# Attention scores issued in groups of up to three steps over three PSUM banks, with the gate projection confined to one bank

A Trainium2 kernel in raw Bass, reviewed for correctness before it was run.

## The reference

~~~python
import jax, jax.numpy as jnp
from jax import lax
import numpy as np
D_MODEL = 1024
BATCH = 1
SEQ = 512
DEPTH = 1
HEAD_DIM = 64
MOBA_HEADS = 8
MOBA_BLOCK = 256
MOBA_TOPK = 3
SWA_Q_HEADS = 8
SWA_KV_HEADS = 2
SWA_WINDOW = 128
N_REL_BUCKETS = 32
REL_MAX_DISTANCE = 2048
D_FF = 4 * D_MODEL
Q_CHUNK = 128
NORM_EPS = 1e-6
MOBA_WIDTH = MOBA_HEADS * HEAD_DIM
SWA_Q_WIDTH = SWA_Q_HEADS * HEAD_DIM
SWA_KV_WIDTH = SWA_KV_HEADS * HEAD_DIM
N_ATTN_HEADS = MOBA_HEADS + SWA_Q_HEADS
IN_WIDTH = 3 * MOBA_WIDTH + SWA_Q_WIDTH + 2 * SWA_KV_WIDTH + 2 * D_MODEL
kernel_name = "hybrid_moba_swa_gated_block"
def rms_norm(x, g):
    xf = x.astype(jnp.float32)
    y = xf * lax.rsqrt(jnp.mean(xf * xf, axis=-1, keepdims=True) + NORM_EPS)
    return (y * g.astype(jnp.float32)).astype(x.dtype)
def rel_bucket(dist):
    n = jnp.maximum(dist, 0)
    exact = N_REL_BUCKETS // 2
    nf = jnp.maximum(n, 1).astype(jnp.float32)
    large = exact + (jnp.log(nf / exact) / np.float32(np.log(REL_MAX_DISTANCE / exact))
                     * (N_REL_BUCKETS - exact)).astype(jnp.int32)
    large = jnp.minimum(large, N_REL_BUCKETS - 1)
    return jnp.where(n < exact, n, large)
def moba_attention(q, k, v, bias_table):
    B, H, S, hd = q.shape
    nb = -(-S // MOBA_BLOCK)
    pad = nb * MOBA_BLOCK - S
    kp = jnp.pad(k, ((0, 0), (0, 0), (0, pad), (0, 0)))
    vp = jnp.pad(v, ((0, 0), (0, 0), (0, pad), (0, 0)))
    kb = kp.reshape(B, H, nb, MOBA_BLOCK, hd)
    vb = vp.reshape(B, H, nb, MOBA_BLOCK, hd)
    kmean = jnp.mean(kb.astype(jnp.float32), axis=3)
    gate = jnp.einsum('bhsd,bhnd->bhsn', q.astype(jnp.float32), kmean)
    qblk = jnp.arange(S) // MOBA_BLOCK
    past = jnp.arange(nb)[None, :] < qblk[:, None]
    gate = jnp.where(past[None, None], gate, -jnp.inf)
    n_sel = min(MOBA_TOPK, nb)
    _, sel = lax.top_k(gate, n_sel)
    sel_valid = sel < qblk[None, None, :, None]
    scale = HEAD_DIM ** -0.5
    n_chunks = S // Q_CHUNK
    q_c = q.reshape(B, H, n_chunks, Q_CHUNK, hd).transpose(2, 0, 1, 3, 4)
    sel_c = sel.reshape(B, H, n_chunks, Q_CHUNK, n_sel).transpose(2, 0, 1, 3, 4)
    val_c = sel_valid.reshape(B, H, n_chunks, Q_CHUNK, n_sel).transpose(2, 0, 1, 3, 4)
    b_ix = jnp.arange(B)[:, None, None, None]
    h_ix = jnp.arange(H)[None, :, None, None]
    h5 = jnp.arange(H)[None, :, None, None, None]
    offs = jnp.arange(MOBA_BLOCK)
    bias_t = bias_table.T.astype(jnp.float32)
    n_past = n_sel * MOBA_BLOCK
    def chunk(args):
        c, qc, sc, vc = args
        qpos = c * Q_CHUNK + jnp.arange(Q_CHUNK)
        kg = kb[b_ix, h_ix, sc]
        vg = vb[b_ix, h_ix, sc]
        lp = jnp.einsum('bhqd,bhqnkd->bhqnk', qc, kg).astype(jnp.float32) * scale
        kpos_p = sc[..., None] * MOBA_BLOCK + offs
        lp = lp + bias_t[h5, rel_bucket(qpos[None, None, :, None, None] - kpos_p)]
        lp = jnp.where(vc[..., None], lp, -jnp.inf)
        ob = (c * Q_CHUNK) // MOBA_BLOCK
        ko = lax.dynamic_index_in_dim(kb, ob, axis=2, keepdims=False)
        vo = lax.dynamic_index_in_dim(vb, ob, axis=2, keepdims=False)
        lo = jnp.einsum('bhqd,bhkd->bhqk', qc, ko).astype(jnp.float32) * scale
        d_o = qpos[:, None] - (ob * MOBA_BLOCK + offs)[None, :]
        lo = lo + bias_t[:, rel_bucket(d_o)][None]
        lo = jnp.where((d_o >= 0)[None, None], lo, -jnp.inf)
        logits = jnp.concatenate([lp.reshape(B, H, Q_CHUNK, n_past), lo], axis=-1)
        p = jax.nn.softmax(logits, axis=-1)
        out = (jnp.einsum('bhqk,bhqkd->bhqd', p[..., :n_past].astype(vg.dtype),
                          vg.reshape(B, H, Q_CHUNK, n_past, hd))
               + jnp.einsum('bhqk,bhkd->bhqd', p[..., n_past:].astype(vo.dtype), vo))
        return out.astype(q.dtype)
    outs = lax.map(chunk, (jnp.arange(n_chunks), q_c, sel_c, val_c))
    return outs.transpose(1, 2, 0, 3, 4).reshape(B, H, S, hd)
def swa_attention(q, k, v, sinks, bias_table):
    B, HQ, S, hd = q.shape
    HKV = k.shape[1]
    G = HQ // HKV
    W = SWA_WINDOW
    nb = S // W
    qb = q.reshape(B, HKV, G, nb, W, hd)
    kb = k.reshape(B, HKV, nb, W, hd)
    vb = v.reshape(B, HKV, nb, W, hd)
    zpad = ((0, 0), (0, 0), (1, 0), (0, 0), (0, 0))
    kband = jnp.concatenate([jnp.pad(kb, zpad)[:, :, :-1], kb], axis=3)
    vband = jnp.concatenate([jnp.pad(vb, zpad)[:, :, :-1], vb], axis=3)
    scale = HEAD_DIM ** -0.5
    logits = jnp.einsum('bkgnqd,bkncd->bkgnqc', qb, kband).astype(jnp.float32) * scale
    kj = jnp.arange(2 * W) - W
    dist = jnp.arange(W)[:, None] - kj[None, :]
    bias = bias_table.T.astype(jnp.float32)[:, rel_bucket(dist)].reshape(HKV, G, 1, W, 2 * W)
    in_win = (dist >= 0) & (dist < W)
    real = (jnp.arange(nb)[:, None] * W + kj[None, :]) >= 0
    mask = in_win[None] & real[:, None, :]
    logits = jnp.where(mask, logits + bias, -jnp.inf)
    sink = jnp.broadcast_to(sinks.astype(jnp.float32).reshape(1, HKV, G, 1, 1, 1),
                            logits.shape[:-1] + (1,))
    p = jax.nn.softmax(jnp.concatenate([logits, sink], axis=-1), axis=-1)[..., :-1]
    out = jnp.einsum('bkgnqc,bkncd->bkgnqd', p.astype(vband.dtype), vband)
    return out.reshape(B, HQ, S, hd).astype(q.dtype)
def _heads(t, n):
    B, S, _ = t.shape
    return t.reshape(B, S, n, HEAD_DIM).transpose(0, 2, 1, 3)
def _merge_heads(t):
    B, H, S, hd = t.shape
    return t.transpose(0, 2, 1, 3).reshape(B, S, H * hd)
def setup_inputs(seed: int = 0) -> dict:
    key = jax.random.key(seed)
    ks = jax.random.split(key, 20)
    f32 = jnp.float32
    nrm = lambda k, shape, s: jax.random.normal(k, shape, f32) * s
    return {
        "x": nrm(ks[0], (BATCH, SEQ, D_MODEL), 1.0),
        "rel_bias": nrm(ks[1], (N_REL_BUCKETS, N_ATTN_HEADS), 0.5),
        "g_mix": 1.0 + nrm(ks[2], (DEPTH, D_MODEL), 0.02),
        "w_in": nrm(ks[3], (DEPTH, D_MODEL, IN_WIDTH), D_MODEL ** -0.5),
        "b_gate": nrm(ks[4], (DEPTH, 2 * D_MODEL), 0.02),
        "q_norm_a": 1.0 + nrm(ks[5], (DEPTH, HEAD_DIM), 0.02),
        "k_norm_a": 1.0 + nrm(ks[6], (DEPTH, HEAD_DIM), 0.02),
        "q_norm_b": 1.0 + nrm(ks[7], (DEPTH, HEAD_DIM), 0.02),
        "k_norm_b": 1.0 + nrm(ks[8], (DEPTH, HEAD_DIM), 0.02),
        "sinks": nrm(ks[9], (DEPTH, SWA_Q_HEADS), 0.5),
        "w_branch_a": nrm(ks[10], (DEPTH, MOBA_WIDTH, D_MODEL), MOBA_WIDTH ** -0.5),
        "w_branch_b": nrm(ks[11], (DEPTH, SWA_Q_WIDTH, D_MODEL), SWA_Q_WIDTH ** -0.5),
        "w_out": nrm(ks[12], (DEPTH, D_MODEL, D_MODEL), D_MODEL ** -0.5),
        "g_ffn": 1.0 + nrm(ks[13], (DEPTH, D_MODEL), 0.02),
        "w_ff1": nrm(ks[14], (DEPTH, D_MODEL, D_FF), D_MODEL ** -0.5),
        "w_ff2": nrm(ks[15], (DEPTH, D_FF, D_MODEL), D_FF ** -0.5),
    }
def reference(x, rel_bias, g_mix, w_in, b_gate, q_norm_a, k_norm_a, q_norm_b, k_norm_b,
              sinks, w_branch_a, w_branch_b, w_out, g_ffn, w_ff1, w_ff2):
    bias_a = rel_bias[:, :MOBA_HEADS]
    bias_b = rel_bias[:, MOBA_HEADS:]
    splits = np.cumsum([MOBA_WIDTH, MOBA_WIDTH, MOBA_WIDTH, SWA_Q_WIDTH,
                        SWA_KV_WIDTH, SWA_KV_WIDTH, D_MODEL]).tolist()
    for l in range(DEPTH):
        h = rms_norm(x, g_mix[l])
        proj = h @ w_in[l]
        qa, ka, va, qb, kb, vb, ga, gb = jnp.split(proj, splits, axis=-1)
        qa = rms_norm(_heads(qa, MOBA_HEADS), q_norm_a[l])
        ka = rms_norm(_heads(ka, MOBA_HEADS), k_norm_a[l])
        va = _heads(va, MOBA_HEADS)
        qb = rms_norm(_heads(qb, SWA_Q_HEADS), q_norm_b[l])
        kb = rms_norm(_heads(kb, SWA_KV_HEADS), k_norm_b[l])
        vb = _heads(vb, SWA_KV_HEADS)
        ya = _merge_heads(moba_attention(qa, ka, va, bias_a))
        yb = _merge_heads(swa_attention(qb, kb, vb, sinks[l], bias_b))
        gate_a = jax.nn.sigmoid((ga + b_gate[l, :D_MODEL]).astype(jnp.float32)).astype(x.dtype)
        gate_b = jax.nn.sigmoid((gb + b_gate[l, D_MODEL:]).astype(jnp.float32)).astype(x.dtype)
        merged = gate_a * (ya @ w_branch_a[l]) + gate_b * (yb @ w_branch_b[l])
        x = x + merged @ w_out[l]
        h2 = rms_norm(x, g_ffn[l])
        x = x + jnp.square(jax.nn.relu(h2 @ w_ff1[l])) @ w_ff2[l]
    return x
_drawn_inputs = setup_inputs
def setup_inputs(seed=0):
    import zlib
    import numpy as np
    out = dict(_drawn_inputs(seed))
    spreads = {}
    factors = {'g_mix': 8.0,
     'b_gate': 8.0,
     'q_norm_a': 8.0,
     'k_norm_a': 8.0,
     'q_norm_b': 8.0,
     'k_norm_b': 8.0,
     'sinks': 29.841,
     'g_ffn': 8.669}
    for name, (base, spread) in spreads.items():
        noise = np.random.default_rng([zlib.crc32(name.encode()), seed]).standard_normal(out[name].shape)
        drawn = base * np.exp(spread * noise) if base else spread * noise
        out[name] = __import__('jax').numpy.asarray(drawn.astype(out[name].dtype))
    for name, factor in factors.items():
        out[name] = (out[name] * factor).astype(out[name].dtype)
    return out
~~~

## The kernel before

This version passed the check below.

Parts that the change does not touch are left out, as marked.

~~~python
import numpy as np
import concourse.bass as bass
from concourse import mybir
from contextlib import ExitStack
D, S, HD, DFF = 1024, 512, 64, 4096
P = 128
KT = D // P
QT = S // P
NBUCKET, MAXDIST, WINDOW = 32, 2048, 128
EPS = 1e-6
MASK = -1e30
NH = 16
N_QKV, N_GATE, N_BRANCH, N_OUT = 18, 16, 8, 8
G_GATE = N_QKV
G_BRANCH = G_GATE + N_GATE
G_OUT = G_BRANCH + N_BRANCH
G_FF = G_OUT + N_OUT
CHUNKS, TILES = 8, 4
N_FF = CHUNKS * TILES
G_DOWN = G_FF + N_FF
N_SLABS = G_DOWN + N_FF
LATE = G_BRANCH + 2
AHEAD = 7
RAW, WS = 4, 2
FIRST = 2
WARM_UP = 10
QKV_KIND = ["k", "q", "q", "v", "q", "v", "q", "v"] + ["k", "q"] * 4 + ["v"] * 2
QKV_TILE = [0, 1, 2, 0, 3, 1, 4, 2] + [5, 9, 6, 10, 7, 11, 8, 12] + [3, 4]
FIRST_A = 8
Y_B, Y_A = 1, 9
C_MIX, C_FFN, C_BGATE, C_NORM, C_SINK, N_PAR = 0, 8, 16, 32, 36, 44
T_A, T_B, N_TAB = 0, 640, 1024
B11, B12, B21, B22 = range(4)
PRODUCTS = 7
X_BANK, Z_BANK, Y_BANK = 0, 2, 4
BANK_OF = [X_BANK, Z_BANK, Y_BANK, X_BANK, Z_BANK, Y_BANK, Z_BANK]
READ_LAST = [3, 6, 5, 0, 1, 2, 4]
OPENS = (0, 1, 2)
SUM_OF = [None, 1, 3, 0, 3, 1, 2]
SLOT = [0, 1, 2, 3, 0, 1, 2]
FREED_BY = [4, 5, 6, 3, 0, 1, 2]
U_ORDER = [0, 4, 1, 2, 3, 5, 6]
T_UNITS, B_UNITS = (1, 2, 4, 6), (0, 3, 5)
STEPS = 4 * NH // 2
def norm_column(slab):
    return C_NORM + (0 if slab < FIRST_A else 2) + (QKV_KIND[slab] == "q")
def build(nc, x_t, slabs, params, table, onehot, tab_dram, out):
    F32, R = mybir.dt.float32, mybir.dt.float32r
    ALU, ACT = mybir.AluOpType, mybir.ActivationFunctionType
    ctx = ExitStack()
    with ctx:
        def sb(name, shape, dt):
            return ctx.enter_context(nc.sbuf_tensor(name, shape, dt))
# ... lines 54 to 57 left out
        def sem(name):
            return ctx.enter_context(nc.semaphore(name))
# ... lines 60 to 64 left out
        qk_lo, qk_lo_again = two("qk_lo", [P, 13, S])
        v_parts = sb("v_parts", [P, 5, QT, 4, HD], R)
        store = sb("store", [P, 16, S], F32)
        pt_hi = sb("pt_hi", [P, QT, S], R)
        pt_lo, pt_lo_again = two("pt_lo", [P, QT, S])
        y_both = sb("y_both", [P, S], F32)
        probs = sb("probs", [P, 4, S], F32)
        bias_m = sb("bias_m", [P, 4, S], F32)
        r_all = sb("r_all", [P, S], F32)
        ident = sb("ident", [P, P], F32)
        ones = sb("ones", [P, 1], F32)
# ... lines 76 to 79 left out
        bank = [ctx.enter_context(nc.psum_tensor(f"bank{i}", [P, 512], F32)) for i in range(8)]
        xsq = [store[:, j, :] for j in (8, 9, 10, 11)]
        x_sum = store[:, 12, :]
        r_inv_sq = store[:, 11, :]
        r_root, r_root_sq = store[:, 6, :], store[:, 10, :]
        sq, mean_sq = [store[:, j, :] for j in (14, 3)], [store[:, j, :] for j in (15, 0)]
        root, root_sq = [store[:, j, :] for j in (8, 1)], [store[:, j, :] for j in (7, 2)]
        fix = store[:, 9, :]
        pre = [store[:, 13, :], store[:, 5, :]]
        sq_hi, sq_lo = [pt_hi[:, j, :] for j in (0, 1)], [pt_lo[:, j, :] for j in (0, 2)]
        pre_v = store[:, 10, :]
        tab = bias_m[0:NH, 0:2, :].rearrange("p a n -> p (a n)")
        hot = probs[0:NBUCKET + 1, 0:2, :].rearrange("p a n -> p (a n)")
        tabw = probs[0:NBUCKET + 1, 2, 0:NH]
        tmp_a, tmp_b = probs[:, 0, :], probs[:, 1, :]
        def flat(block):
            return block.rearrange("p a n -> p (a n)")
        v_block = [v_parts[:, j, :, :, :].rearrange("p t a d -> p (t a d)") for j in range(5)]
        raw_b = [flat(bias_m[:, 0:2, :]), flat(bias_m[:, 2:4, :]),
                 flat(qk_hi_again[:, 8:10, :]), flat(qk_hi_again[:, 10:12, :])]
        t_1, t_2 = flat(qk_lo_again[:, 8:10, :]), flat(qk_lo_again[:, 10:12, :])
        unit_from = [raw_b[B11], t_2, t_1, raw_b[B21], raw_b[B12], raw_b[B22], t_2]
        unit_hi = v_block[0:4]
        unit_lo = [v_block[4], flat(pt_hi[:, 0:2, :]), flat(pt_hi[:, 2:4, :]), flat(pt_lo[:, 0:2, :])]
        u_raw = probs
        def u_block(row, part):
            return u_raw[:, row:row + 3:2, S // 2 * part:S // 2 * (part + 1)]
# ... lines 107 to 111 left out
        u_from = [a11, s_2, a21, a12, s_3, s_4, a22]
        sums = [[store[:, 8 + 2 * (m + 2 * (j // 2)) + j % 2, :] for m in range(2)] for j in range(4)]
        common = [pt_lo_again[:, 2 + m, :] for m in range(2)]
        x1_rows = store[:, 8:16, :].rearrange("p (t a) n -> p t (a n)", a=2)
        ms2, r2 = softmax[:, 0, 0:QT], softmax[:, 1, 0:QT]
        arrived = [sem(f"slab_arrived{i}") for i in range(RAW)]
        x_arrived = [sem(f"x_arrived{i}") for i in range(KT)]
# ... lines 119 to 126 left out
        slab_done = sem("slab_done")
        acc_read = sem("acc_read")
        x_hi_ready, x_lo_ready = sem("x_hi_ready"), sem("x_lo_ready")
        xsq_ready, xsum_ready = sem("xsq_ready"), sem("xsum_ready")
# ... lines 131 to 140 left out
        vt_done, v_hi_ready, v_lo_ready = sem("vt_done"), sem("v_hi_ready"), sem("v_lo_ready")
        scores_done, max_ready = sem("scores_done"), sem("max_ready")
        sink_ready, exp_ready = sem("sink_ready"), sem("exp_ready")
        rec_ready, probs_ready = sem("rec_ready"), sem("probs_ready")
# ... lines 145 to 157 left out
        t_ready, t_lo_ready, b_lo_ready = sem("t_ready"), sem("t_lo_ready"), sem("b_lo_ready")
        unit_hi_ready = sem("unit_hi_ready")
        product_done, sum_read = sem("product_done"), sem("sum_read")
        rest_sum_ready = sem("rest_sum_ready")
        out_ready = sem("out_ready")
        def qk_count(slab):
            return sum(kind != "v" for kind in QKV_KIND[:slab])
        def v_count(slab):
            return sum(kind == "v" for kind in QKV_KIND[:slab])
        def read(g):
            return g - N_QKV + 1
        def acc(g):
            return bank[(0, 1, 2, 6, 7)[g % 5]]
        def is_v(g):
            return QKV_KIND[g] == "v"
        N_QK, N_V = qk_count(N_QKV), v_count(N_QKV)
        def key_tiles(i, qt):
            return QT - 1 - qt, min(2, qt + 1) if i < 8 else qt + 1
        HEADS = [slice(0, HD), slice(HD, P)]
        def units(step):
            p, qt = step // QT, QT - 1 - step % QT
            return [(2 * step + e, 2 * p + e, e, qt) for e in range(2)]
        def slot(u):
            return (u % 4) ^ 2
        def reversed_tiles(i, qt):
            k0, nk = key_tiles(i, qt)
            return slice(P * k0, P * (k0 + nk))
        def scores_at(i, e, qt):
            at = S // 2 if (qt % 2 == 0 if i < 8 else qt == 0) else 0
            return bank[3 + e][:, at:at + P * key_tiles(i, qt)[1]]
        def score_steps(step):
            if STEPS // 2 <= step and step % QT < 2:
                return (step,)
            return (step, step + 1) if step % 2 == 0 else ()
        def q_tile(i):
            return (1 + i // 2) if i < 8 else (Y_A + i // 2 - 4)
        def k_tile(i):
            return 0 if i < 8 else 5 + i // 2 - 4
        def y_tile(p):
            return (Y_B + p) if p < 4 else (Y_A + p - 4)
        def branch_banks(n):
            return (bank[3], bank[1]) if n % 2 else (bank[0], bank[4])
        def y_bank(e):
            return bank[2] if e else bank[7]
        def y_part(i):
            return store[0:HD, 14 + i % 2, :] if i < NH - 4 else bias_m[0:HD, i % 2, :]
        def unit_count(k, c):
            return c * PRODUCTS + (k + 1)
        def u_count(k, c):
            return c * PRODUCTS + (U_ORDER.index(k) + 1)
        def product_count(k, m, c):
            return c * (2 * PRODUCTS) + (2 * PRODUCTS + 2 * k + m + 1)
        def freed_count(k, c):
            return product_count(FREED_BY[k], 1, c) - (2 * PRODUCTS if FREED_BY[k] >= k else 0)
        def sum_at(k, m):
            return common[m] if k == 0 else sums[SUM_OF[k]][m]
        def tokens(j, m):
            return m + 2 * (j // 2)
        def factor(j, m):
            t = tokens(j, m)
            return r2[:, t:t + 1]
# ... lines 219 to 224 left out
        def _(sp):
# ... lines 226 to 233 left out
            def load_bias(i):
                if i >= 4:
                    sp.wait_ge(max_ready, 8 * (i // 2 - 1))
                else:
                    sp.wait_ge(tab_stored, 16)
                at, n = (T_B, 2 * P) if i < 8 else (T_A, S)
                src = bass.AP(tensor=tab_dram.tensor, offset=i * N_TAB + at, ap=[[1, P], [1, n]])
                sp.dma_start(bias_m[:, i % 4, 0:n], src).then_inc(bias_arrived[i % 4], 16)
            sp.dma_start(par[:, :], params).then_inc(par_arrived, 16)
            for k in range(KT):
                sp.dma_start(store[:, k, :], x_t[k]).then_inc(x_arrived[k], 16)
            load_first(sp, 1)
            load_rest(sp, 1)
# ... lines 247 to 250 left out
            def slab_of(c, g):
                if isinstance(c, int):
                    return slabs[c * TILES + g]
                at = sp.snap(c * TILES + g)
                return slabs[bass.ds(at, 1)].rearrange("a p n -> (a p) n")
            for g in range(2, G_FF + AHEAD):
                if g == 16:
                    sp.wait_ge(tab_copied, 2)
                    sp.dma_start(tab_dram, tab).then_inc(tab_stored, 16)
                if g == 17:
                    for i in range(4):
                        load_bias(i)
                if g >= G_GATE + 7 and (g - G_GATE - 3) % 2 == 0 and g - G_GATE - 3 < NH:
                    load_bias(g - G_GATE - 3)
                    load_bias(g - G_GATE - 2)
                if G_BRANCH + 6 <= g < G_OUT + 6:
                    n = g - G_BRANCH - 6
                    sp.wait_ge(acc_read, read(G_BRANCH + n))
                    sp.dma_start(store[:, n, :], x_t[n]).then_inc(x2_arrived[n], 16)
                if G_OUT + 5 <= g < G_OUT + 9:
                    if g == G_OUT + 5:
                        sp.wait_ge(max_ready, 2 * STEPS)
                        sp.wait_ge(slab_done, G_OUT)
                    b = (B11, B12, B22, B21)[g - G_OUT - 5]
# ... lines 275 to 293 left out
            loads(CHUNKS - 2, [AHEAD])
            for n, (j, m) in enumerate((j, m) for j in (0, 3, 1, 2) for m in range(2)):
                sp.wait_ge(out_ready, n + 1)
                sp.dma_start(out[tokens(j, m)][:, S * (j % 2):S * (j % 2 + 1)], sums[j][m]).then_inc(out_stored, 16)
            sp.wait_ge(out_stored, 16 * 8)
        @block.gpsimd
        def _(pool):
# ... lines 301 to 313 left out
            def normalise(step):
                for u, i, e, qt in units(step):
                    n = P * key_tiles(i, qt)[1]
                    pool.wait_ge(rec_ready, step + 1)
# ... lines 318 to 357 left out
        def _(act):
# ... lines 359 to 380 left out
            for k in range(KT):
                if k == 3:
                    split_hi(2)
                if k > 4:
                    act.wait_ge(xsum_ready, k - 4)
                act.activation(xsq[k % 4] if k else x_sum, store[:, k, :], ACT.Square).then_inc(xsq_ready, 1)
            def qkv_square(g):
                n = qk_count(g)
# ... lines 389 to 454 left out
            def gate(n):
                for j in (n, 8 + n):
                    act.wait_ge(acc_read, read(G_GATE + j))
                    act.activation(store[:, j, :], store[:, j, :], ACT.Sigmoid,
                                   bias=par[:, C_BGATE + j:C_BGATE + j + 1]).then_inc(gate_ready, 1)
# ... lines 460 to 497 left out
            for n in range(N_OUT):
                act.wait_ge(acc_read, read(G_OUT + n))
                act.activation(qk_hi[:, n, :], store[:, n, :], ACT.Copy,
                               scale=par[:, C_FFN + n:C_FFN + n + 1]).then_inc(x1_hi_ready, 1)
# ... lines 502 to 571 left out
        def _(dve):
# ... lines 573 to 580 left out
            for a in (1, 3):
                col = par[:, C_NORM + a:C_NORM + a + 1]
                dve.tensor_scalar(col, col, HD ** -0.5, None, ALU.mult).then_inc(par_ready, 1)
            sinks = par[:, C_SINK:C_SINK + 8]
            dve.tensor_scalar(sinks, sinks, -1.0, None, ALU.mult).then_inc(par_ready, 1)
            def split_first(g):
                part = slice(0, FIRST * P)
# ... lines 588 to 595 left out
            for k in range(KT):
# ... lines 597 to 600 left out
                dve.wait_ge(x_hi_ready, k + 1)
                dve.scalar_tensor_tensor(out=x_lo[:, k, :], in0=store[:, k, :],
                                         scalar=par[:, C_MIX + k:C_MIX + k + 1],
                                         in1=x_hi[:, k, :].bitcast(F32), op0=ALU.mult,
# ... lines 605 to 625 left out
            def x_mean_square():
                dve.wait_ge(ms_done, 1)
                dve.tensor_scalar(r_inv_sq, bank[5][:, :], EPS, None, ALU.add).then_inc(ms_ready, 1)
                dve.wait_ge(ms_ready, 1)
            def qk_mean(g):
# ... lines 631 to 650 left out
            def v_scale(g):
# ... lines 652 to 654 left out
                if n:
                    dve.wait_ge(vt_done, n)
                dve.tensor_tensor(pre_v[:, ::-1], acc(g)[:, :], r_all[:, :], ALU.mult).then_inc(pre_v_ready, 1)
            def v_split_lo(g):
                t = QKV_TILE[g]
                dve.wait_ge(v_hi_ready, v_count(g) + 1)
                dve.tensor_tensor(v_parts[:, t, :, 1::2, :],
                                  bank[5][:, :].rearrange("p (t e d) -> p t e d", t=QT, e=2),
                                  v_parts[:, t, :, 0::2, :].bitcast(F32),
                                  ALU.subtract).then_inc(v_lo_ready, 1)
            def table_half(h):
                dve.wait_ge(tab_done, h + 1)
                dve.tensor_copy(tab[:, S * h:S * h + S], bank[5][0:NH, :]).then_inc(tab_copied, 1)
            qk_split_squares(0)
            qk_split_squares(1)
            x_mean_square()
            qk_mean(0)
            qk_mean(1)
            for g in range(2, N_QKV):
                if g in (10, 11):
                    table_half(g - 10)
                if not is_v(g):
                    qk_split_squares(g)
                else:
                    v_scale(g)
                if g == 2:
                    dve.wait_ge(r_root_ready, 3)
                    refine(r_all[:, :], r_root, r_root_sq, r_inv_sq, r_ready, 2)
                    qk_norm(0)
                    qk_norm(1)
                if is_v(g - 1):
                    v_split_lo(g - 1)
                if g >= 3 and not is_v(g - 1):
                    qk_norm(g - 1)
                if not is_v(g):
                    qk_mean(g)
            def scores_max(u, i, e, qt):
                n = P * key_tiles(i, qt)[1]
                step = u // 2
                dve.wait_ge(scores_done, u + 3 if len(score_steps(step)) == 2 else u + 1)
                if qt == QT - 1:
                    dve.wait_ge(bias_arrived[i % 4], 16 * (i // 4 + 1))
                if u >= 4:
                    dve.wait_ge(pt_done, u - 3)
                dve.tensor_tensor_reduce(
                    out=probs[:, u % 4, 0:n], in0=scores_at(i, e, qt), in1=bias_m[:, i % 4, 0:n],
                    scale=-1.0, scalar=par[:, C_SINK + i:C_SINK + i + 1] if i < 8 else 3e38,
                    op0=ALU.add, op1=ALU.min, accum_out=neg[:, u % 8:u % 8 + 1]).then_inc(max_ready, 1)
            def reciprocals(step):
                dve.wait_ge(exp_ready, 2 * step + 2)
                c = 2 * step % 8
                dve.reciprocal(rec[:, c:c + 2], den[:, c:c + 2]).then_inc(rec_ready, 1)
            def probs_t_lo(u, i, e, qt):
                keys = reversed_tiles(i, qt)
                dve.wait_ge(pt_hi_ready, u + 1)
                dve.tensor_tensor(pt_lo[:, slot(u), keys], bank[5 + e][:, keys], pt_hi[:, slot(u), keys].bitcast(F32),
                                  ALU.subtract).then_inc(pt_lo_ready, 1)
            def gate_scale(j):
                dve.wait_ge(slab_done, G_GATE + j + 1)
                dve.tensor_tensor(store[:, j, :], bank[j % 2][:, :], r_all[:, :],
                                  ALU.mult).then_inc(acc_read, 1)
            def y_sums(p):
                for i in (2 * p, 2 * p + 1):
                    dve.wait_ge(y_part_ready, i + 1)
                    if p:
                        dve.wait_ge(y_lo_ready, p)
                    dve.tensor_tensor(y_both[HEADS[i % 2], :], y_bank(i % 2)[0:HD, :], y_part(i),
                                      ALU.add).then_inc(y_sum_ready, 1)
            def y_lo(p):
                dve.wait_ge(y_hi_ready, p + 1)
                dve.tensor_tensor(qk_lo[:, y_tile(p), :], y_both[:, :], qk_hi[:, y_tile(p), :].bitcast(F32),
                                  ALU.subtract).then_inc(y_lo_ready, 1)
            dve.wait_ge(par_ready, 3)
            for step in range(STEPS + 2):
                if 0 < step <= STEPS:
                    reciprocals(step - 1)
                for e in range(2):
                    if step >= 2:
                        probs_t_lo(*units(step - 2)[e])
                    if step < STEPS:
                        scores_max(*units(step)[e])
                    if step == 0 and e == 1:
                        v_split_lo(N_QKV - 1)
                if step >= 2 and step % 2 == 0:
                    gate_scale((step - 2) // 2)
                if step >= 6 and step % 4 == 2:
                    y_sums(step // 4 - 1)
            y_sums(NH // 2 - 1)
            y_lo(NH // 2 - 1)
            for n in range(N_BRANCH):
                g = G_BRANCH + n
                dve.wait_ge(slab_done, g + 1)
                dve.wait_ge(gate_ready, 2 * n + 2)
                if n:
                    dve.wait_ge(m_lo_ready, n)
                dve.tensor_tensor(tmp_a, branch_banks(n)[1][:, :], store[:, n, :],
                                  ALU.mult).then_inc(part_ready, 1)
                dve.tensor_tensor(tmp_b, branch_banks(n)[0][:, :], store[:, 8 + n, :],
                                  ALU.mult).then_inc(acc_read, 1)
                if g + 2 == LATE:
                    dve.wait_ge(w_hi_ready, LATE + 3)
                    dve.wait_ge(w_lo_ready, LATE - 1)
                    dve.tensor_tensor(w_lo[:, LATE % WS, :], w_raw[:, LATE % RAW, :],
                                      w_hi[:, LATE % WS, :].bitcast(F32), ALU.subtract).then_inc(w_lo_ready, 1)
                dve.wait_ge(part_ready, n + 1)
                dve.wait_ge(acc_read, read(g))
                dve.tensor_tensor(tmp_a, tmp_a, tmp_b, ALU.add).then_inc(m_ready, 1)
                dve.wait_ge(m_hi_ready, n + 1)
                dve.tensor_tensor(x_lo[:, n, :], tmp_a, x_hi[:, n, :].bitcast(F32),
                                  ALU.subtract).then_inc(m_lo_ready, 1)
            for n in range(N_OUT):
                g = G_OUT + n
                dve.wait_ge(slab_done, g + 1)
                dve.wait_ge(x2_arrived[n], 16)
                dve.tensor_tensor(store[:, n, :], bank[5 + n % 2][:, :], store[:, n, :],
                                  ALU.add).then_inc(acc_read, 1)
                dve.wait_ge(x1_hi_ready, n + 1)
                dve.scalar_tensor_tensor(out=qk_lo[:, n, :], in0=store[:, n, :],
                                         scalar=par[:, C_FFN + n:C_FFN + n + 1],
                                         in1=qk_hi[:, n, :].bitcast(F32), op0=ALU.mult,
# ... lines 775 to 833 left out
            u_sums(0)
            dve.wait_ge(ms2_ready, QT)
            dve.tensor_scalar(r2, ms2, 1.0 / D, EPS, ALU.mult, ALU.add).then_inc(r2_ready, 1)
            dve.wait_ge(r2_ready, 1)
# ... lines 838 to 879 left out
        def _(pe):
            def products(out_, pairs, start, stop):
                last = None
                for a, (wh, wl, xh, xl) in enumerate(pairs):
                    first, end = start and a == 0, stop and a == len(pairs) - 1
                    pe.matmul(out_, wh, xh, start=first, stop=False)
                    pe.matmul(out_, wh, xl, start=False, stop=False)
                    last = pe.matmul(out_, wl, xh, start=False, stop=end)
                return last
            def weight(g, kt):
                c = slice(P * kt, P * kt + P)
                return w_hi[:, g % WS, c], w_lo[:, g % WS, c]
            def slab_part(g, acc, moving, kts, start=True, stop=True):
                return products(acc[:, :], [weight(g, kt) + moving(kt) for kt in kts], start, stop)
            def from_x(kt):
                return x_hi[:, kt, :], x_lo[:, kt, :]
            def from_qk(kt):
# ... lines 897 to 905 left out
            def v_transpose(g):
# ... lines 907 to 909 left out
                else:
                    pe.wait_ge(ms_ready, 1)
                for t in range(QT):
                    last = pe.transpose(bank[5][:, P * t:P * t + P], pre_v[:, P * t:P * t + P], ident[:, :])
                last.then_inc(vt_done, 1)
            def after(g):
                if is_v(g):
                    v_transpose(g)
                else:
                    head_norm_sum(g)
            def qkv_read(g):
                if is_v(g):
                    pe.wait_ge(pre_v_ready, v_count(g) + 1)
                else:
                    pe.wait_ge(pre_ready, qk_count(g) + 1)
            def table_product(h):
# ... lines 926 to 931 left out
                pe.matmul(bank[5][0:NH, :], tabw, hot[:, S * h:S * h + S], start=True, stop=True).then_inc(tab_done, 1)
            def mean_square(total, out_):
                return pe.matmul(out_[:, :], ones[:, :].to_broadcast([P, P]), total, start=True, stop=True)
            pe.wait_ge(const_ready, 1)
            for _ in range(WARM_UP):
# ... lines 937 to 939 left out
            AFTER = {(3, 0): 0, (3, 2): 1, (3, 7): 2, (5, 3): 3}
            AFTER.update({(g, KT - 1): g - 1 for g in range(5, N_QKV)})
            def low_x(kt, stop):
                pe.wait_ge(x_lo_ready, kt + 1)
# ... lines 944 to 955 left out
                    low_x(kt - 1, False)
            low_x(KT - 1, True).then_inc(slab_done, 1)
            for g in range(N_QKV):
                if g > 1:
                    pe.wait_ge(w_lo_ready, g)
                if g >= 5:
                    qkv_read(g - 5)
                if g == 0:
                    continue
                for kt in range(KT):
                    if g == 1:
                        if kt < FIRST:
                            pe.wait_ge(first_ready, 2)
                        else:
                            pe.wait_ge(rest_ready, 2)
                    last = slab_part(g, acc(g), from_x, [kt], kt == 0, kt == KT - 1)
                    if (g, kt) == (2, KT - 1):
                        pe.wait_ge(xsum_ready, KT - 1)
                        mean_square(x_sum, bank[5]).then_inc(ms_done, 1)
                    if (g, kt) in AFTER:
                        if AFTER[g, kt] == N_QKV - 2:
                            pe.wait_ge(tab_copied, 2)
                        after(AFTER[g, kt])
                    if (g, kt) in ((10, 2), (11, 2)):
                        table_product(g - 10)
                last.then_inc(slab_done, 1)
            def scores(step):
                steps = score_steps(step)
                if step and steps:
                    pe.wait_ge(max_ready, 2 * step)
                for of in steps:
                    for a in range(3):
                        for u, i, e, qt in units(of):
                            k0, nk = key_tiles(i, qt)
                            q = (qk_lo if a == 1 else qk_hi)[HEADS[e], q_tile(i), P * qt:P * qt + P]
                            k = (qk_lo if a == 2 else qk_hi)[HEADS[e], k_tile(i), P * k0:P * (k0 + nk)]
                            last = pe.matmul(scores_at(i, e, qt), q, k, start=(a == 0), stop=(a == 2))
                            if a == 2:
                                last.then_inc(scores_done, 1)
            def probs_transpose(step):
                for u, i, e, qt in units(step):
                    pe.wait_ge(probs_ready, u + 1)
                    if u >= 2:
                        pe.wait_ge(pt_lo_ready, u - 1)
                    k0, nk = key_tiles(i, qt)
                    for j in range(nk):
                        r = P * (k0 + j)
                        last = pe.transpose(bank[5 + e][:, r:r + P], probs[:, u % 4, P * j:P * j + P], ident[:, :])
                    last.then_inc(pt_done, 1)
            def values(step):
                for (u, i, e, high), (_, _, _, low) in zip(units(step - 1), units(step)):
                    pe.wait_ge(pt_lo_ready, u + 3)
                    if high == QT - 1 and i >= 2:
                        pe.wait_ge(y_sum_ready, i - 1)
                    v = 0 if i < 8 else 1 + i // 2 - 4
                    of = {qt: set(range(key_tiles(i, qt)[0], sum(key_tiles(i, qt)))) for qt in (low, high)}
                    shared = sorted(of[low] & of[high])
                    work = [(r, low, 2) for r in shared] + [(r, qt, 1) for qt in (low, high)
                                                            for r in sorted(of[qt] - set(shared))]
                    for r, qt, count in work:
                        at = e if qt == low else e + 2
                        slots, qs = slice(at, at + 2 * count - 1, 2), slice(P * qt, P * (qt + count))
                        keys = slice(P * r, P * r + P)
                        both = v_parts[:, v, r, 2 * e:2 * e + 2, :].rearrange("p a d -> p (a d)")
                        pe.matmul(y_bank(e)[:, qs], both, pt_hi[:, slots, keys],
                                  start=(count == 2 and r == shared[0]), stop=False, skip_group_check=True)
                        last = pe.matmul(y_bank(e)[0:HD, qs], v_parts[:, v, r, 2 * e, :], pt_lo[:, slots, keys],
                                         start=False, stop=((r, qt, count) == work[-1]), skip_group_check=True)
                    if low == 0:
                        last.then_inc(pv_done, 1)
            def gate_part(j, kts, stop):
                g = G_GATE + j
                if kts[0] == 0:
                    pe.wait_ge(w_lo_ready, g)
                    if j < 2:
                        qkv_read(g - 3)
                    else:
                        pe.wait_ge(acc_read, read(g - 2))
                last = slab_part(g, bank[j % 2], from_x, kts, kts[0] == 0, stop)
                if stop:
                    last.then_inc(slab_done, 1)
            pe.wait_ge(qk_lo_ready, qk_count(FIRST_A))
            pe.wait_ge(ss_read, N_QK)
            for step in range(STEPS):
                if step == 2:
                    pe.wait_ge(pre_ready, N_QK)
                    pe.wait_ge(pre_v_ready, N_V)
                    pe.wait_ge(v_lo_ready, N_V)
                if step == STEPS // 2:
                    pe.wait_ge(qk_lo_ready, N_QK)
                scores(step)
                if step >= 2:
                    probs_transpose(step - 2)
                kts = [0, 1, 2, 3] if step % 2 == 0 else [4, 5, 6, 7]
                gate_part(step // 2, kts, step % 2 == 1)
                if step == 0:
                    after(N_QKV - 1)
                if step >= 3 and step % 2:
                    values(step - 2)
            def branch_b(n, kts=(0, 1, 2, 3)):
                g = G_BRANCH + n
                if kts[0] == 0:
                    pe.wait_ge(w_lo_ready, g)
                    if n == 0:
                        pe.wait_ge(acc_read, read(g - 2))
                    elif n == 1:
                        pe.wait_ge(max_ready, 2 * STEPS)
                    else:
                        pe.wait_ge(acc_read, read(g - 2))
                slab_part(g, branch_banks(n)[0], lambda kt: from_qk(Y_B + kt), kts, kts[0] == 0, kts[-1] == 3)
            def branch_a(n, kts):
                last = slab_part(G_BRANCH + n, branch_banks(n)[1], lambda kt: from_qk(Y_A + kt - 4), kts,
                                 kts[0] == 4, kts[-1] == 7)
                if kts[-1] == 7:
                    last.then_inc(slab_done, 1)
            probs_transpose(STEPS - 2)
            branch_b(0, (0, 1))
            probs_transpose(STEPS - 1)
            branch_b(0, (2, 3))
            values(STEPS - 1)
            pe.wait_ge(max_ready, 2 * STEPS)
            pe.wait_ge(y_lo_ready, NH // 2 - 1)
            branch_a(0, [4, 5, 6])
            branch_b(1)
            pe.wait_ge(y_lo_ready, NH // 2)
            branch_a(0, [7])
            pe.wait_ge(acc_read, read(G_BRANCH - 1))
            branch_a(1, [4, 5, 6, 7])
            for n in range(2, N_BRANCH):
                branch_b(n)
                branch_a(n, [4, 5, 6, 7])
            def out_part(n, kts):
                g = G_OUT + n
                if kts[0] == 0:
                    pe.wait_ge(w_lo_ready, g)
                    if n >= 2:
                        pe.wait_ge(acc_read, read(g - 2))
                for kt in kts:
                    if n == 0:
                        pe.wait_ge(m_lo_ready, kt + 1)
                    last = slab_part(g, bank[5 + n % 2], from_x, [kt], kt == 0, kt == KT - 1)
                if kts[-1] == KT - 1:
                    last.then_inc(slab_done, 1)
            def x1_transpose(n):
                pe.wait_ge(acc_read, read(G_OUT + n))
                if n >= 5:
                    pe.wait_ge(x1_rows_ready, n - 4)
                for t in range(QT):
                    last = pe.transpose(bank[n % 5][:, P * t:P * t + P], store[:, n, P * t:P * t + P], ident[:, :])
                    if (n, t) == (N_OUT - 2, 0):
                        last.then_inc(product_done, 2 * PRODUCTS)
# ... lines 1107 to 1115 left out
            def up(j, c):
                g = G_FF + j
                pe.wait_ge(w_lo_ready, c * TILES + g)
                if j >= 2:
                    pe.wait_ge(relu_ready, c * TILES + (j - 1))
                slab_part(g, bank[7 - j % 2], from_qk, range(KT)).then_inc(slab_done, 1)
            def product(k, c, final=False):
                if k in T_UNITS:
# ... lines 1124 to 1127 left out
                if k == 0:
                    pe.wait_ge(x1_rows_ready, KT)
                high, low = (halves(of[SLOT[k]]) for of in (unit_hi, unit_lo))
                for m in range(2):
                    back = READ_LAST[k]
                    if final and k == 6:
                        pe.wait_ge(out_ready, 3 + m)
                    else:
                        pe.wait_ge(sum_read, product_count(back, m, c) - (2 * PRODUCTS if back >= k else 0))
                    out_ = bank[BANK_OF[k] + m][:, :]
                    for p in range(2):
                        at = slice(S // 2 * p + P * m, S // 2 * p + P * m + P)
                        u_high, u_low = x_hi[:, k, at], x_lo[:, k, at]
                        pe.matmul(out_, u_high, high[:, p, :], start=(k in OPENS and p == 0), stop=False,
                                  skip_group_check=True)
                        pe.matmul(out_, u_high, low[:, p, :], start=False, stop=False, skip_group_check=True)
# ... lines 1144 to 1147 left out
            for kt in range(KT):
                pe.wait_ge(x1_lo_ready, kt + 1)
                last = slab_part(G_FF, bank[7], from_qk, [kt], kt == 0, kt == KT - 1)
            last.then_inc(slab_done, 1)
            x1_transpose(N_OUT - 1)
# ... lines 1153 to 1168 left out
def distance_onehot():
    hot = np.zeros((NBUCKET + 1, N_TAB), np.float32)
    for at, n, limit in ((T_A, T_B, S), (T_B, N_TAB - T_B, WINDOW)):
        d = np.arange(n) - (P - 1)
        row = np.where((d >= 0) & (d < limit), rel_bucket(d), NBUCKET)
        hot[row, at + np.arange(n)] = 1.0
    return hot
def as_slabs(w):
    n = w.shape[1] // P
    return w.reshape(KT, P, n, P).transpose(2, 1, 0, 3).reshape(n, P, D)
def kernel(**inputs):
# ... lines 1180 to 1201 left out
    def twice(v):
        return np.tile(v.reshape(-1, 1), (2, 1))
    params = np.concatenate(
        [columns(a["g_mix"]), columns(a["g_ffn"]), columns(a["b_gate"]), twice(a["k_norm_b"]),
         twice(a["q_norm_b"]), twice(a["k_norm_a"]), twice(a["q_norm_a"]),
         np.tile(a["sinks"].reshape(1, 8)[:, order_b], (P, 1))], axis=1)
# ... lines 1208 to 1215 left out
    aps = [nc.dram_tensor(k, v.shape, F32, kind="ExternalInput").ap() for k, v in arrays.items()]
    tab_dram = nc.dram_tensor("tab_dram", (NH, N_TAB), F32, kind="Internal").ap()
    out = nc.dram_tensor("out", (QT, P, D), F32, kind="ExternalOutput").ap()
# ... lines 1219 to 1222 left out
~~~

## The change

The change lets TensorE issue the attention scores of up to three steps at a time, so it waits less often for the row-maximum pass on VectorE. The gate slabs now accumulate in bank 0 alone, and their read-out moves to the top of VectorE's step. That frees bank 1 for the one step of a group whose scores do not fit in banks 3 and 4. `score_pairs` staggers the two heads so that TensorE still alternates between row halves while the two heads take turns in bank 1.

~~~diff
--- before.py
+++ after.py
@@ -181,15 +181,35 @@
             return (u % 4) ^ 2
         def reversed_tiles(i, qt):
             k0, nk = key_tiles(i, qt)
             return slice(P * k0, P * (k0 + nk))
-        def scores_at(i, e, qt):
-            at = S // 2 if (qt % 2 == 0 if i < 8 else qt == 0) else 0
-            return bank[3 + e][:, at:at + P * key_tiles(i, qt)[1]]
-        def score_steps(step):
-            if STEPS // 2 <= step and step % QT < 2:
-                return (step,)
-            return (step, step + 1) if step % 2 == 0 else ()
+        SCORE_GROUPS = [(0, 1, 2), (3, 4, 5), (6, 7, 8), (9, 10, 11), (12, 13, 14), (15, 16)]
+        for at in range(STEPS // 2 + 1, STEPS, QT):
+            SCORE_GROUPS += [(at, at + 1, at + 2)] + [(at + 3,)] * (at + 3 < STEPS)
+        assert [at for group in SCORE_GROUPS for at in group] == list(range(STEPS))
+        def score_group(step):
+            return next(group for group in SCORE_GROUPS if step in group)
+        def score_width(step):
+            _, i, _, qt = units(step)[0]
+            return P * key_tiles(i, qt)[1]
+        def third(group):
+            widths = {at: score_width(at) for at in group}
+            total = sum(widths.values())
+            return next((at for at in reversed(group) if total > S and widths[at] <= S // 2
+                         and total - widths[at] <= S), None)
+        def scores_at(step, e):
+            group = score_group(step)
+            width = score_width(step)
+            if step == third(group):
+                return bank[1][:, S // 2 * e:S // 2 * e + width]
+            at = sum(score_width(of) for of in group if of < step and of != third(group))
+            return bank[3 + e][:, at:at + width]
+        def score_pairs(group):
+            own = [at for at in group if at != third(group)]
+            extra = [at for at in group if at == third(group)]
+            if not extra:
+                return list(zip(own, own))
+            return list(zip(own[:1] + extra + own[1:], own + extra))
         def q_tile(i):
             return (1 + i // 2) if i < 8 else (Y_A + i // 2 - 4)
         def k_tile(i):
             return 0 if i < 8 else 5 + i // 2 - 4
@@ -690,15 +710,15 @@
                     qk_mean(g)
             def scores_max(u, i, e, qt):
                 n = P * key_tiles(i, qt)[1]
                 step = u // 2
-                dve.wait_ge(scores_done, u + 3 if len(score_steps(step)) == 2 else u + 1)
+                dve.wait_ge(scores_done, 2 * (score_group(step)[-1] + 1))
                 if qt == QT - 1:
                     dve.wait_ge(bias_arrived[i % 4], 16 * (i // 4 + 1))
                 if u >= 4:
                     dve.wait_ge(pt_done, u - 3)
                 dve.tensor_tensor_reduce(
-                    out=probs[:, u % 4, 0:n], in0=scores_at(i, e, qt), in1=bias_m[:, i % 4, 0:n],
+                    out=probs[:, u % 4, 0:n], in0=scores_at(step, e), in1=bias_m[:, i % 4, 0:n],
                     scale=-1.0, scalar=par[:, C_SINK + i:C_SINK + i + 1] if i < 8 else 3e38,
                     op0=ALU.add, op1=ALU.min, accum_out=neg[:, u % 8:u % 8 + 1]).then_inc(max_ready, 1)
             def reciprocals(step):
                 dve.wait_ge(exp_ready, 2 * step + 2)
@@ -710,9 +730,9 @@
                 dve.tensor_tensor(pt_lo[:, slot(u), keys], bank[5 + e][:, keys], pt_hi[:, slot(u), keys].bitcast(F32),
                                   ALU.subtract).then_inc(pt_lo_ready, 1)
             def gate_scale(j):
                 dve.wait_ge(slab_done, G_GATE + j + 1)
-                dve.tensor_tensor(store[:, j, :], bank[j % 2][:, :], r_all[:, :],
+                dve.tensor_tensor(store[:, j, :], bank[0][:, :], r_all[:, :],
                                   ALU.mult).then_inc(acc_read, 1)
             def y_sums(p):
                 for i in (2 * p, 2 * p + 1):
                     dve.wait_ge(y_part_ready, i + 1)
@@ -725,8 +745,10 @@
                 dve.tensor_tensor(qk_lo[:, y_tile(p), :], y_both[:, :], qk_hi[:, y_tile(p), :].bitcast(F32),
                                   ALU.subtract).then_inc(y_lo_ready, 1)
             dve.wait_ge(par_ready, 3)
             for step in range(STEPS + 2):
+                if step >= 2 and step % 2 == 0:
+                    gate_scale((step - 2) // 2)
                 if 0 < step <= STEPS:
                     reciprocals(step - 1)
                 for e in range(2):
                     if step >= 2:
@@ -734,10 +756,8 @@
                     if step < STEPS:
                         scores_max(*units(step)[e])
                     if step == 0 and e == 1:
                         v_split_lo(N_QKV - 1)
-                if step >= 2 and step % 2 == 0:
-                    gate_scale((step - 2) // 2)
                 if step >= 6 and step % 4 == 2:
                     y_sums(step // 4 - 1)
             y_sums(NH // 2 - 1)
             y_lo(NH // 2 - 1)
@@ -979,18 +999,20 @@
                     if (g, kt) in ((10, 2), (11, 2)):
                         table_product(g - 10)
                 last.then_inc(slab_done, 1)
             def scores(step):
-                steps = score_steps(step)
-                if step and steps:
+                group = score_group(step)
+                if step != group[0]:
+                    return
+                if step:
                     pe.wait_ge(max_ready, 2 * step)
-                for of in steps:
+                for pair in score_pairs(group):
                     for a in range(3):
-                        for u, i, e, qt in units(of):
+                        for u, i, e, qt in (units(of)[e] for e, of in enumerate(pair)):
                             k0, nk = key_tiles(i, qt)
                             q = (qk_lo if a == 1 else qk_hi)[HEADS[e], q_tile(i), P * qt:P * qt + P]
                             k = (qk_lo if a == 2 else qk_hi)[HEADS[e], k_tile(i), P * k0:P * (k0 + nk)]
-                            last = pe.matmul(scores_at(i, e, qt), q, k, start=(a == 0), stop=(a == 2))
+                            last = pe.matmul(scores_at(u // 2, e), q, k, start=(a == 0), stop=(a == 2))
                             if a == 2:
                                 last.then_inc(scores_done, 1)
             def probs_transpose(step):
                 for u, i, e, qt in units(step):
@@ -1026,17 +1048,18 @@
             def gate_part(j, kts, stop):
                 g = G_GATE + j
                 if kts[0] == 0:
                     pe.wait_ge(w_lo_ready, g)
-                    if j < 2:
+                    if j:
+                        pe.wait_ge(acc_read, read(g - 1))
+                    else:
                         qkv_read(g - 3)
-                    else:
-                        pe.wait_ge(acc_read, read(g - 2))
-                last = slab_part(g, bank[j % 2], from_x, kts, kts[0] == 0, stop)
+                last = slab_part(g, bank[0], from_x, kts, kts[0] == 0, stop)
                 if stop:
                     last.then_inc(slab_done, 1)
             pe.wait_ge(qk_lo_ready, qk_count(FIRST_A))
             pe.wait_ge(ss_read, N_QK)
+            qkv_read(N_QKV - 2)
             for step in range(STEPS):
                 if step == 2:
                     pe.wait_ge(pre_ready, N_QK)
                     pe.wait_ge(pre_v_ready, N_V)
@@ -1056,9 +1079,9 @@
                 g = G_BRANCH + n
                 if kts[0] == 0:
                     pe.wait_ge(w_lo_ready, g)
                     if n == 0:
-                        pe.wait_ge(acc_read, read(g - 2))
+                        pe.wait_ge(acc_read, read(g - 1))
                     elif n == 1:
                         pe.wait_ge(max_ready, 2 * STEPS)
                     else:
                         pe.wait_ge(acc_read, read(g - 2))
~~~

## The check

The check is the build for the chip, then a run in the instruction-level simulator with its race detector on. The run must end, and the outputs must be finite and agree with the reference within bounds. The ways it can end:

A. it passes
B. a data race: two accesses to the same memory (SBUF, PSUM or DRAM) that nothing orders, a PSUM bank conflict among them
C. a semaphore race: a wait that different increments can meet, or an increment or clear that is not ordered with a wait and can change what the wait sees
D. deadlock or hang: instructions wait on each other for ever, whether the build finds the cycle, the simulator stops, or the run times out
E. NaN or inf turns up in an output or on the way
F. wrong values: finite, but they differ from the reference by more than the check allows
G. a read of memory that was never written or still holds another tile's data, or an access out of bounds
H. the build refuses the kernel: no space, an operand or instruction that the hardware rules do not allow, or a check of the builder such as low-precision accumulation
I. the chip stops the program with an error

## The review, before the run

**Layout.** Widths per step are 256, 256, 256, 128 for steps 0–15 and 512, 384, 256, 128 after that.
- `third` gives 2, 5, 8, 11, 14 for the first five groups.
- It gives 15 for `(15, 16)`, 18, 22, 26 and 30 for the later triples, and None for 20, 24 and 28.
- Every slice stays within 512 columns: step 17 takes 0:384, step 19 takes 384:512, and step 18 goes to bank 1.
- The assertion over `SCORE_GROUPS` holds.

**Two heads in bank 1 (least trusted).** Both heads of the third step share bank 1, at columns 0 and 256, on all 128 partitions. The Trainium skill's PSUM page says a start matmul clears the written-bits of the whole 2 KiB bank in every quadrant it writes. The two accumulations must therefore not be open together.

For a triple, `zip(own[:1] + extra + own[1:], own + extra)` gives for example (0,0), (2,1), (1,2). Head 0 closes its bank 1 group before head 1 opens its own, which is safe.

For `(15, 16)`, `own` is [16] and `extra` is [15]. Both lists become [16, 15], so the pairs are (16,16), (15,15). The second pair runs `for a in range(3)` over both heads in bank 1:
1. a=0, e=0: start, writes columns 0:128.
2. a=0, e=1: start, writes columns 256:384 and clears the bits of columns 0:128.
3. a=1, e=0: no start, bits clear, so q_lo·k_hi overwrites q_hi·k_hi.
4. a=2, e=0: adds q_hi·k_lo to that.

Unit 30 (head slot 6, query tile 0) loses its main product. Head 1 is intact, since no later start follows its own.

The norm gains are scaled by 8, so true logits have a spread of tens. What is left is two small correction products plus the bias. The softmax for 128 tokens of one head is therefore wrong, and values with spread about 8 pass on to the branch, output and feed-forward products. The result stays finite, but the error is far above rounding.

Nothing reports this on the way unless the matmul's accumulation-group check objects, since these calls do not pass `skip_group_check`. The heads also sit on different row halves. On silicon, two row tiles writing one bank could collide as well.

**Step 16 operands.** Step 16's matmuls now issue at step 15, ahead of `if step == STEPS // 2: pe.wait_ge(qk_lo_ready, N_QK)`. `qk_norm(15)` precedes `v_scale(17)` on VectorE, and TensorE waited for `pre_v_ready, N_V` at step 2. If `qk_norm` writes `qk_lo`, as its place suggests, in-order completion covers the read. The existing code already relies on such order: `store[:, n, :]` is reloaded after `acc_read`, not `part_ready`. The body of `qk_norm` is not shown, so some race risk remains.

**Score semaphores.** Each group adds 2·len to `scores_done`, and the waiter needs `2 * (score_group(step)[-1] + 1)`, the exact running total. The order inside a group does not matter. `pe.wait_ge(max_ready, 2 * step)` at a group's first step covers all earlier reads of banks 1, 3 and 4.

**Bank 1 hand-over.** Slab 16 used bank 1, and the new `qkv_read(N_QKV - 2)` waits for its read. At the end, `max_ready, 2 * STEPS` precedes `branch_a(1)`. Safe.

**Bank 0.** `gate_part(0)` waits for slab 15, and later parts wait for `read(g - 1)`. `branch_b(0)` waits for gate 15. Safe.

**Deadlock.** `gate_part(j)` at TensorE step 2j needs `gate_scale(j-1)` at the top of VectorE step 2j. That needs only work TensorE finished by step 2j−1. `gate_scale(15)` at step 32 needs slab 33, finished at step 31. No cycle.

**Store reuse.** `gate_scale(14)` at step 30 still follows `y_sums(5)` at step 26, the last reader of `store` 14. Safe.

Chances: A 6%, B 15%, C 1%, D 2%, E 2%, F 57%, G 2%, H 13%, I 2%.

Forecast: F

## The result

The version failed with a data race.

~~~text
PsumBankConflict: PSUM bank conflict (core 0): PE WRITE(bank1) and the earlier PE WRITE(bank1) both use PSUM bank 1, partitions 0-31, and nothing orders them: the earlier instruction is PE instruction #498 and engine PE is only synchronized with PE instructions through #459. PSUM collision: two Tensor Engine matmuls from different row tiles (stationary operands at SBUF partitions 0 and 64, tiling mode 64x128) write the same PSUM bank quadrant (partitions 0-127 and 0-127) without ordering. The PE array runs different row tiles of one tiling mode concurrently; on trn2 this is NRT error 1004 (PSUM_COLLISION) at 4 or more fp32 columns per matmul and silently wrong sums at 1-2 columns. Order the two with a semaphore wait, or put them on different banks. (neuron-cc's scheduler fences such pairs, in a pass concourse does not run; Tile serializes the accesses to each PSUM bank.)
Prior Instruction I-3570 :  PE Matmult out=[dt.float32@bank1_set:[[512, 128], [1, 256]]] in=[dt.float32r@qk_lo_set+256:[[6656, 64], [1, 256]], dt.float32r@qk_hi_set+640:[[6656, 64], [1, 128]]] start_tensor_calc=False stop_tensor_calc=True tile_size=(64, 128) tile_position=(0, 0)  update:S[scores_done]++1
Current Instruction I-3573 :  PE Matmult out=[dt.float32@bank1_set+256:[[512, 128], [1, 256]]] in=[dt.float32r@qk_hi_set+426240:[[6656, 64], [1, 256]], dt.float32r@qk_hi_set+426624:[[6656, 64], [1, 128]]] start_tensor_calc=True stop_tensor_calc=False tile_size=(64, 128) tile_position=(64, 0) 
~~~

## The repair

A later version passed the same check. Against the failing version:

~~~diff
--- before.py
+++ after.py
@@ -176,21 +176,21 @@
         HEADS = [slice(0, HD), slice(HD, P)]
         def units(step):
             p, qt = step // QT, QT - 1 - step % QT
             return [(2 * step + e, 2 * p + e, e, qt) for e in range(2)]
         def slot(u):
             return (u % 4) ^ 2
         def reversed_tiles(i, qt):
             k0, nk = key_tiles(i, qt)
             return slice(P * k0, P * (k0 + nk))
-        SCORE_GROUPS = [(0, 1, 2), (3, 4, 5), (6, 7, 8), (9, 10, 11), (12, 13, 14), (15, 16)]
-        for at in range(STEPS // 2 + 1, STEPS, QT):
-            SCORE_GROUPS += [(at, at + 1, at + 2)] + [(at + 3,)] * (at + 3 < STEPS)
+        SCORE_GROUPS = [(0, 1, 2), (3, 4, 5), (6, 7, 8), (9, 10, 11), (12, 13), (14, 15)]
+        for at in range(STEPS // 2, STEPS, QT):
+            SCORE_GROUPS += [(at,), (at + 1, at + 2, at + 3)]
         assert [at for group in SCORE_GROUPS for at in group] == list(range(STEPS))
         def score_group(step):
             return next(group for group in SCORE_GROUPS if step in group)
         def score_width(step):
             _, i, _, qt = units(step)[0]
             return P * key_tiles(i, qt)[1]
         def third(group):
             widths = {at: score_width(at) for at in group}
             total = sum(widths.values())
@@ -200,21 +200,19 @@
             group = score_group(step)
             width = score_width(step)
             if step == third(group):
                 return bank[1][:, S // 2 * e:S // 2 * e + width]
             at = sum(score_width(of) for of in group if of < step and of != third(group))
             return bank[3 + e][:, at:at + width]
         def score_pairs(group):
             own = [at for at in group if at != third(group)]
             extra = [at for at in group if at == third(group)]
-            if not extra:
-                return list(zip(own, own))
-            return list(zip(own[:1] + extra + own[1:], own + extra))
+            return list(zip(extra + own, (extra + own)[::-1] if extra else own))
         def q_tile(i):
             return (1 + i // 2) if i < 8 else (Y_A + i // 2 - 4)
         def k_tile(i):
             return 0 if i < 8 else 5 + i // 2 - 4
         def y_tile(p):
             return (Y_B + p) if p < 4 else (Y_A + p - 4)
         def branch_banks(n):
             return (bank[3], bank[1]) if n % 2 else (bank[0], bank[4])
         def y_bank(e):
@@ -1000,18 +998,20 @@
                         table_product(g - 10)
                 last.then_inc(slab_done, 1)
             def scores(step):
                 group = score_group(step)
                 if step != group[0]:
                     return
                 if step:
                     pe.wait_ge(max_ready, 2 * step)
                 for pair in score_pairs(group):
+                    if pair[1] == third(group):
+                        pe.wait_ge(scores_done, 2 * group[0] + 1)
                     for a in range(3):
                         for u, i, e, qt in (units(of)[e] for e, of in enumerate(pair)):
                             k0, nk = key_tiles(i, qt)
                             q = (qk_lo if a == 1 else qk_hi)[HEADS[e], q_tile(i), P * qt:P * qt + P]
                             k = (qk_lo if a == 2 else qk_hi)[HEADS[e], k_tile(i), P * k0:P * (k0 + nk)]
                             last = pe.matmul(scores_at(u // 2, e), q, k, start=(a == 0), stop=(a == 2))
                             if a == 2:
                                 last.then_inc(scores_done, 1)
             def probs_transpose(step):
~~~

## Which parts matter

Each of these was run through the same check:

- only the part of the repair at lines 185 to 187 (from `SCORE_GROUPS = [(0, 1, 2), (3, 4, 5), (6, 7, 8), (9, 10, 11), (12, 13,`) of the failing version: failed with a data race, as before
- only the part of the repair at lines 209 to 211 (from `if not extra:`) of the failing version: failed with a data race, as before
- only the part of the repair at lines 1009 to 1009 (from `for a in range(3):`) of the failing version: failed with a data race, as before
- the repair without its part at lines 185 to 187 (from `SCORE_GROUPS = [(0, 1, 2), (3, 4, 5), (6, 7, 8), (9, 10, 11), (12, 13,`) of the failing version: passed the check
- the repair without its part at lines 209 to 211 (from `if not extra:`) of the failing version: failed with a data race, as before
- the repair without its part at lines 1009 to 1009 (from `for a in range(3):`) of the failing version: failed with a data race, as before

## Why

**The fault.** `scores_at` sends both heads of the step that `third(group)` picks to one bank: `bank[1][:, S // 2 * e:S // 2 * e + width]`. The heads take their operands from `HEADS = [slice(0, HD), slice(HD, P)]`, so head 0's stationary operand starts at partition 0 and head 1's at partition 64. These are two row tiles of the array. Before the change every score went to `bank[3 + e]`, so the two row tiles never shared a bank. Now they do, and `scores` waits at most once per group, with `pe.wait_ge(max_ready, 2 * step)`, and not at all at step 0. Nothing waits between its pairs.

**How the message comes about.** The first group is `(0, 1, 2)`, with widths 256, 256 and 256, so `third` returns 2. `score_pairs` gives (0,0), (2,1), (1,2).

- The earlier instruction reads keys at offset 256 from `qk_lo` and queries at 640 from `qk_hi`. 640 is tile 1 (512) plus 128, so `qt` is 1 and the step is 2. It is head 0 at a=2, in pair (2,1), writing bank 1 columns 0:256.
- The current instruction has offsets 426240 and 426624. Less 64 rows of 6656, these are 256 and 640. It is head 1 of step 2 at a=0, in pair (1,2), writing bank 1 columns 256:512.

Between them come head 1 of step 1 at a=2 and head 0 of step 1 at a=0. That fits the names I-3570 and I-3573, three apart. Head 0's group has stopped, but a stop flag orders nothing, and neither does program order across row tiles in the checker's model. TensorE has no wait covering #498, so the write is refused.

**What the repair does.** Two parts work together, and the runs show that both are needed.

- The new `score_pairs` puts the third step first for head 0 and last for head 1. Group `(0, 1, 2)` becomes (2,1), (0,0), (1,2). The first `scores_done` increment of the group is then head 0's last write to bank 1.
- Before head 1's turn, `pe.wait_ge(scores_done, 2 * group[0] + 1)` waits for exactly that increment. Earlier groups have added 2 per step, so the count stands at `2 * group[0]` when the group starts.

With the wait alone, the first increment of the group comes from head 0 of `own[0]` in bank 3. The threshold is met without covering bank 1, so the race stays. With the reordering alone there is no wait. The parts run alone, and the repair without either one, all raced.

This is a cure. The increment is attached to the matmul itself, so the wait covers its completion, and head 1 writes only after it.

**What is not needed.** The repair passed without the new `SCORE_GROUPS`. With the old groups and the new pairing, `(15, 16)` becomes (15,16), (16,15), so the heads of step 15 no longer run in bank 1 within one pair. The gate's move to bank 0 and the earlier `gate_scale` are kept unchanged by the repair.

**Not settled.** By its code, the failing version would also have held both heads' accumulations of `(15, 16)` open in bank 1 at once. The run stopped in the first group, so whether that would have given wrong values was not run. The part runs say "data race, as before" without printing their messages.

## On a chip

Harm on a chip is plausible: the Trainium skill's PSUM page reports that writes from different row tiles into one bank and quadrant raise error 1004 at four or more fp32 columns, and these write 256. Whether this exact spacing, with two other matmuls between, overlaps enough to collide is not shown. The pair (15,15) interleaves the two heads directly in bank 1, and by the same page the second start also clears the first head's written-bits.

## The review in hindsight

The review missed the first failure at this step: "Head 0 closes its bank 1 group before head 1 opens its own, which is safe." It took the end of an accumulation group as an ordering of the two writes. It checked the written-bits but not whether the writes could run concurrently.

It had the needed fact, since it wrote of `(15, 16)` that "On silicon, two row tiles writing one bank could collide as well." It did not carry that back to the triples, where the same two row halves write the same bank. `HEADS[e]` in the stationary operand, `bank[1]` for both values of `e`, and the absence of any wait inside `for pair in score_pairs(group)` show it in the first group, long before step 15.

The reading of `(15, 16)` was careful and its pairing arithmetic was right. The repair's pairing would also separate those heads under the old groups, and its new groups take step 15 out of bank 1. But it is a later fault, and the forecast F rested on reaching it. The race was given 15%, partly for an unrelated doubt about `qk_lo`.

## What to carry to other kernels

When a change places outputs of matmuls with different row halves, in one tiling mode, in one PSUM bank and quadrant, check for a semaphore wait or an explicit drain between them. Disjoint columns, closed accumulation groups and program order on TensorE did not satisfy the check. When adding such a wait, confirm which instruction supplies the increment that meets it: here the wait worked only once the order of pairs made the bank 1 write the first increment of the group.
